# A change to a kernel

A Trainium2 kernel in Tile. Each change is traced through the code before it is run; then its result is given, and at the end why.

## The inputs

From the reference program:

~~~python
D_MODEL = 2048
BATCH = 1
SEQ = 256
DEPTH = 1
HEAD_DIM = 128
MOBA_HEADS = 8
MOBA_BLOCK = 256
MOBA_TOPK = 3
DSA_HEADS = 8
IDX_HEADS = 16
IDX_DIM = 64
DSA_TOPK_MAX = 256
D_FF = 4 * D_MODEL
ROPE_THETA = 10000.0
Q_CHUNK = 32
RMS_EPS = 1e-6
MOBA_W = MOBA_HEADS * HEAD_DIM
DSA_W = DSA_HEADS * HEAD_DIM
IN_SIZES = (3 * MOBA_W, 3 * DSA_W, IDX_HEADS * IDX_DIM, IDX_DIM, IDX_HEADS, D_MODEL, D_MODEL)
D_IN = 3 * MOBA_W + 3 * DSA_W + IDX_HEADS * IDX_DIM + IDX_DIM + IDX_HEADS + 2 * D_MODEL
kernel_name = 'hybrid_moba_dsa_gated_block'
_drawn_inputs = setup_inputs
def setup_inputs(seed: int = 0) -> dict:
    key = jax.random.key(seed)
    ks = jax.random.split(key, 16)
    f32 = jnp.float32
    def nrm(k, shape, fan_in, mult=1.0):
        return jax.random.normal(k, shape, f32) * (mult * fan_in ** -0.5)
    def gain(k):
        return 1.0 + 0.02 * jax.random.normal(k, (DEPTH, D_MODEL), f32)
    return {
        'x': jax.random.normal(ks[0], (BATCH, SEQ, D_MODEL), f32),
        'c': jax.random.normal(ks[1], (BATCH, D_MODEL), f32),
        'w_ada': nrm(ks[2], (DEPTH, D_MODEL, 6 * D_MODEL), D_MODEL),
        'b_ada': 0.02 * jax.random.normal(ks[3], (DEPTH, 6 * D_MODEL), f32),
        'g_pre_mix': gain(ks[4]),
        'g_post_mix': gain(ks[5]),
        'w_in': nrm(ks[6], (DEPTH, D_MODEL, D_IN), D_MODEL),
        'w_moba_out': nrm(ks[7], (DEPTH, MOBA_W, D_MODEL), MOBA_W),
        'w_dsa_out': nrm(ks[8], (DEPTH, DSA_W, D_MODEL), DSA_W),
        'w_o': nrm(ks[9], (DEPTH, D_MODEL, D_MODEL), D_MODEL),
        'g_pre_ffn': gain(ks[10]),
        'g_post_ffn': gain(ks[11]),
        'w_ff1': nrm(ks[12], (DEPTH, D_MODEL, D_FF), D_MODEL),
        'w_ff2': nrm(ks[13], (DEPTH, D_FF, D_MODEL), D_FF),
    }
def setup_inputs(seed=0):
    import zlib
    import numpy as np
    out = dict(_drawn_inputs(seed))
    spreads = {}
    factors = {'g_post_mix': 5.017, 'g_pre_ffn': 19.365, 'g_post_ffn': 22.533}
    for name, (base, spread) in spreads.items():
        noise = np.random.default_rng([zlib.crc32(name.encode()), seed]).standard_normal(out[name].shape)
        drawn = base * np.exp(spread * noise) if base else spread * noise
        out[name] = __import__('jax').numpy.asarray(drawn.astype(out[name].dtype))
    for name, factor in factors.items():
        out[name] = (out[name] * factor).astype(out[name].dtype)
    return out
~~~

## The kernel

This version passes the check below. Lines that stand in the diff are not repeated here, as marked.

~~~python
from contextlib import ExitStack
import numpy as np
import concourse.bass as bass
import concourse.tile as tile
from concourse import mybir
from concourse._compat import with_exitstack
F32 = mybir.dt.float32
F32R = mybir.dt.float32r
I32 = mybir.dt.int32
AF = mybir.ActivationFunctionType
ALU = mybir.AluOpType
AX = mybir.AxisListType
P = 128
D = 2048
T = 256
# ... lines 16 to 21 stand in the diff
IH = 16
ID = 64
DFF = 4 * D
TOPK = 64
EPS = 1e-6
NEG = -1e30
GONE = -3e38
MOBA0, DSA0, QI0 = 0, 3072, 6144
GA0, GB0 = 7248, 9296
IDXW = 368
COL = {f"{a}{n}{i}": c + s * NH * HD + i * CW for a, c in (("m", MOBA0), ("d", DSA0))
       for s, n in enumerate("qkv") for i in range(2)}
IQ = ["iq0", "iq1", "iq2"]
SWEPT = ["mq0", "mk0", "mq1", "mk1", "mv0", "mv1", "dq0", "dk0", "dq1", "dk1"]
WHOLE = [COL[n] for n in ("dv0", "dv1")] + [g + n * CW for g in (GA0, GB0) for n in range(NC)]
# ... lines 37 to 43 stand in the diff
    return IDXW if name in IQ else CW
def sweep():
    names = IQ + SWEPT
    done = dict.fromkeys(names, 0)
    out = [(s, k) for k in range(FIRST) for s in ("sc", "sh")]
    here = FIRST
    seen = [FIRST] * LAG
    loaded = FIRST * H_LOAD
    worked = loaded + 3
    shift = None
    while min(done.values()) < KT:
        if here < KT and shift is None and loaded + H_LOAD + LEAD <= worked:
            out.append(("sc", here))
            shift = here
            loaded += H_LOAD
        usable = seen[-LAG]
        n = next((n for n in names if done[n] < usable), None)
        if n is None:
            n = "none"
            worked = max(worked, loaded + 1)
        elif usable < KT:
            n = max(names, key=lambda n: usable - done[n])
        if n in done:
            out.append((n, done[n], usable))
            b = (usable - done[n]) * width(n) / CW
            done[n] = usable
            loaded += W_LOAD * b
            worked = max(worked, loaded) + W_WORK * b
        if shift is not None:
            out.append(("sh", shift))
            here = shift + 1
            shift = None
        seen.append(here)
    return out
def sweep_units():
    return [(v[0], k, min(4, v[2] - k)) for v in sweep() if len(v) == 3 for k in range(v[1], v[2], 4)]
def column(name):
    return QI0 + IQ.index(name) * IDXW if name in IQ else COL[name]
def constants():
    out = np.zeros((P, C_END), np.float32)
    out[:, C_ID:C_ID + P] = np.eye(P, dtype=np.float32)
    p = np.arange(P)
    for t, c0, w in ((0, 0, P), (1, P, T)):
        out[:, C_MASK + c0:C_MASK + c0 + w] = np.where(np.arange(w)[None] <= (t * P + p)[:, None], 0.0, NEG)
    for half, c, s in ((HD // 2, C_COS, C_SIN), (ID // 2, C_COSI, C_SINI)):
        inv = np.power(10000.0, (-np.arange(half, dtype=np.float32) / np.float32(half)).astype(np.float64))
        ang = np.arange(T, dtype=np.float32)[:, None] * inv.astype(np.float32)[None]
        for t in range(NT):
            a = ang[t * P:(t + 1) * P]
            out[:, c + t * half:c + (t + 1) * half] = np.cos(a)
            out[:, s + 2 * t * half:s + (2 * t + 1) * half] = -np.sin(a)
            out[:, s + (2 * t + 1) * half:s + (2 * t + 2) * half] = np.sin(a)
    return out
def unit(w, c, k0, j, cw):
    return w[k0 * P:(k0 + j) * P, c:c + cw].reshape(j, P, cw).transpose(1, 0, 2).reshape(-1)
def win_units():
    units = [(column(n), k, j, width(n)) for n, k, j in sweep_units()]
# ... lines 101 to 106 stand in the diff
    return np.concatenate([unit(w, *u) for u in units])
@with_exitstack
def tile_layer(ctx: ExitStack, tc: tile.TileContext, xT, x, c, ada, bT, gT, consts,
               w_in, w_moba, w_dsa, w_o, w_ff1, w_ff2, out):
    nc = tc.nc
    V, S, G, TE = nc.vector, nc.scalar, nc.gpsimd, nc.tensor
    PSUM = bass.MemoryType.PSUM
# ... lines 114 to 125 stand in the diff
        return cp.tile([P, NT, CW], F32, name=name, tag=i)
# ... lines 127 to 142 stand in the diff
    items = []
    ready = set()
    later = {}
    at = [0]
    def defer(fn, n=1):
        later.setdefault(at[0] + n, []).append(fn)
    def load(item, dram, off, n):
        item["w"] = raw()
# ... lines 151 to 160 stand in the diff
            src = item["w"][:, b0 * cw:b0 * cw + n]
            S.copy(wh[:, :n], src)
            V.tensor_tensor(wl[:, :n], src, wh[:, :n].bitcast(F32), ALU.subtract)
# ... lines 164 to 200 stand in the diff
    nc.gpsimd.dma_start(con[:, :P], consts[:, :P])
    b_sb = cp.tile([P, 6 * KT], F32, name="b_sb")
    nc.gpsimd.dma_start(b_sb, bT)
    g_sb = cp.tile([P, 4, KT], F32, name="g_sb")
    nc.gpsimd.dma_start(g_sb, gT)
    for sec in (1, 4):
        V.tensor_scalar(b_sb[:, sec * KT:(sec + 1) * KT], b_sb[:, sec * KT:(sec + 1) * KT], 1.0, None, ALU.add)
    ident = con[:, C_ID:C_ID + P]
    mask = con[:, C_MASK:C_MASK + 3 * P]
    cB = cp.tile([P, D], F32, name="cB")
    for n in range(NC):
        sg = tmpt("sg")[0:1, :]
        cn = c_row[:, n * CW:(n + 1) * CW]
        S.activation(sg, cn, AF.Sigmoid)
        V.tensor_tensor(sg, sg, cn, ALU.mult)
        ps = bank(("tp", "sc")[n % 2], "psc")
        TE.matmul(ps, ones[0:1, :], sg, start=True, stop=True)
        S.copy(cB[:, n * CW:(n + 1) * CW], ps)
    mod = cp.tile([P, 6 * KT], F32, name="mod")
    def ada_item(sec, k, post=None):
        i = sec * KT + k
        it = {}
        def dot():
            w = it["w"]
            V.scalar_tensor_tensor(w, w, 1.0, cB, ALU.mult, ALU.mult, accum_out=mod[:, i:i + 1])
            if post:
                post()
        it.update(load=lambda: load(it, ada, i * P * D, D), split=dot, mm=None)
        return it
    def columns(dst, sec, k0, j):
        V.tensor_tensor(dst, mod[:, sec * KT + k0:sec * KT + k0 + j], b_sb[:, sec * KT + k0:sec * KT + k0 + j], ALU.add)
# ... lines 232 to 238 stand in the diff
            V.tensor_tensor(sq[:, 0:4], sq[:, 0:4], sq[:, 4 * h:4 * h + 4], ALU.add)
    for h in (2, 1):
        V.tensor_tensor(sq[:, 0:h], sq[:, 0:h], sq[:, h:2 * h], ALU.add)
    pss = bank("tp", "pss")
    for t in range(NT):
        TE.matmul(pss[:, t:t + 1], sq[:, 0, t * P:(t + 1) * P], ones[:, 0:1], start=True, stop=True)
    rc = rsqrt_mean(pss[:, :NT], NT, "rx")
    rd = tmpt("rd")
    for t in range(NT):
        V.tensor_scalar(rd[:, t * P:(t + 1) * P], ident, rc[:, t:t + 1], None, ALU.mult)
    prx = bank("sc", "prx")
# ... lines 250 to 257 stand in the diff
        scales(sc, 1, k, 1, 0)
        columns(sh, 0, k, 1)
# ... lines 260 to 289 stand in the diff
        if name == "sc":
            items.append(ada_item(1, k0))
            continue
# ... lines 293 to 300 stand in the diff
            items.append(dict(load=lambda: nc.sync.dma_start(con[:, P:], consts[:, P:]), split=lambda: None, mm=None))
    def rope_piece(xv, nh, half, c, s, t, eng):
        cos = con[:, c + t * half:c + (t + 1) * half]
        sin = con[:, s + 2 * t * half:s + 2 * (t + 1) * half].rearrange("p (b e) -> p b e", b=2)
        x3 = xv.rearrange("p (h e) -> p h e", e=half)
        x4 = xv.rearrange("p (h b e) -> p h b e", b=2, e=half)
        b = tmpt("rb")[:, :nh * 2 * half]
        b4 = b.rearrange("p (h b e) -> p h b e", b=2, e=half)
        for e in range(2):
            eng.tensor_tensor(b4[:, :, e, :], x4[:, :, 1 - e, :],
                              sin[:, e, None, :].to_broadcast([P, nh, half]), ALU.mult)
        eng.tensor_tensor(x3, x3, cos[:, None, :].to_broadcast([P, 2 * nh, half]), ALU.mult)
        eng.tensor_tensor(xv, xv, b, ALU.add)
    KI, WI = IH * ID, IH * ID + ID
    BLK = ((0, 0, P), (1, P, T))
    score = cp.tile([P, 3 * P], F32, name="score")
    maskD = cp.tile([P, 3 * P], F32, name="maskD")
    def indexer():
        while "iq2" not in ready:
            yield
        for t in range(NT):
            for h0, hn in ((0, 8), (8, 8), (16, 1)):
                rope_piece(iq[:, t, h0 * ID:(h0 + hn) * ID], hn, ID // 2, C_COSI, C_SINI, t, V)
                if hn > 1:
                    yield
        kk2 = tmpt("kk2")[:, :NT * 2 * ID].rearrange("p (t s e) -> p t s e", t=NT, s=2)
        for s in range(2):
# ... lines 328 to 334 stand in the diff
            TE.transpose(ps[:, t * P:(t + 1) * P], kk2[:, t].rearrange("p s e -> p (s e)"), ident)
        S.copy(iT[:, 8], ps[:, :T])
        for hp in range(0, IH // 2, 2):
            ps = bank("tp", "pti")
            for a in range(2):
                for t in range(NT):
                    TE.transpose(ps[:, (2 * a + t) * P:(2 * a + t + 1) * P],
                                 iq[:, t, (hp + a) * P:(hp + a + 1) * P], ident)
            S.copy(iT[:, hp:hp + 2], ps.rearrange("p (a t) -> p a t", a=2))
            yield
        ready.add("iqT")
        for h in range(IH):
            b0 = (h % 2) * ID
            ps = bank("sc", "psi")
            for t, c0, w in BLK:
                TE.matmul(ps[:, c0:c0 + w], iT[b0:b0 + ID, h // 2, t * P:(t + 1) * P],
                          iT[b0:b0 + ID, 8, :w], start=True, stop=True)
            rel = tmpt("rel")
            S.activation(rel[:, :3 * P], ps[:, :3 * P], AF.Relu)
            for t, c0, w in BLK:
                r, sc = rel[:, c0:c0 + w], score[:, c0:c0 + w]
                if h == 0:
                    V.tensor_scalar(sc, r, wi[:, t, h:h + 1], None, ALU.mult)
                else:
                    V.scalar_tensor_tensor(sc, r, wi[:, t, h:h + 1], sc, ALU.mult, ALU.add)
            if h % 2:
                yield
    def topk():
        V.tensor_tensor(score, score, mask, ALU.add)
        for r in range(TOPK // 8):
            for t, c0, w in BLK:
                m8 = sm.tile([P, 8], F32, name="m8", tag="m8")
                V.max(m8, score[:, c0:c0 + w])
                V.match_replace(score[:, c0:c0 + w], m8, score[:, c0:c0 + w], GONE)
            if r % 2:
                yield
        V.tensor_scalar(maskD, score, GONE, NEG, ALU.not_equal, ALU.mult)
        V.tensor_tensor(maskD, maskD, mask, ALU.add)
    SCALE = HD ** -0.5
    o_acts = {}
    def heads(pre, msk, o0):
        st = {}
        def q_and_k(h):
            ps = bank("tp", "ptq")
            hc = slice((h % 4) * HD, (h % 4 + 1) * HD)
            for a, n in enumerate("qk"):
                for t in range(NT):
                    TE.transpose(ps[:, (2 * a + t) * P:(2 * a + t + 1) * P], proj[f"{pre}{n}{h // 4}"][:, t, hc], ident)
            st[h] = tmpt("qk")
            S.copy(st[h], ps)
            ready.add(f"{pre}T{h}")
        def scores(h):
            qk = st[h].rearrange("p (a t) -> p a t", a=2)
            ps = bank("sc", "pss")
            for t, c0, w in BLK:
                TE.matmul(ps[:, c0:c0 + w], qk[:, 0, t * P:(t + 1) * P], qk[:, 1, :w], start=True, stop=True)
            e = tmpt("e")
            m = sm.tile([P, 6], F32, name="st", tag="st")
            V.scalar_tensor_tensor(e[:, :3 * P], ps[:, :3 * P], SCALE, msk, ALU.mult, ALU.add)
            for t, c0, w in BLK:
                V.tensor_reduce(m[:, t:t + 1], e[:, c0:c0 + w], op=ALU.max, axis=AX.X)
            V.tensor_scalar(m[:, 0:2], m[:, 0:2], -1.0, None, ALU.mult)
            for t, c0, w in BLK:
                S.activation(e[:, c0:c0 + w], e[:, c0:c0 + w], AF.Exp, bias=m[:, t:t + 1], scale=1.0,
                             accum_out=m[:, 2 + t:3 + t])
            V.reciprocal(m[:, 4:6], m[:, 2:4])
            for t, c0, w in BLK:
                S.mul(e[:, c0:c0 + w], e[:, c0:c0 + w], m[:, 4 + t:5 + t])
            st[h] = e
        def turned(h):
            ps = bank("tp", "ptp")
            for i in range(3):
                TE.transpose(ps[:, i * P:(i + 1) * P], st[h][:, i * P:(i + 1) * P], ident)
            st[h] = tmpt("pT")
# ... lines 409 to 424 stand in the diff
                while f"{pre}v{(i - 3) // 4}" not in ready:
                    yield
                values(i - 3)
            if 2 <= i < NH + 2:
                turned(i - 2)
            if 1 <= i < NH + 1:
                scores(i - 1)
            if i < NH:
                q_and_k(i)
            yield
    def dsa_rope():
        for n in ("dq0", "dk0", "dq1", "dk1"):
            while n not in ready:
                yield
            for t in range(NT):
                rope_piece(proj[n][:, t], 4, HD // 2, C_COS, C_SIN, t, V)
                yield
    def together(*gens):
        gens = list(gens)
        while gens:
            for g in list(gens):
                if next(g, "end") == "end":
                    gens.remove(g)
            if gens:
                yield
    def beside():
        yield from indexer()
        yield from together(topk(), heads("m", mask, 0), dsa_rope())
        yield from heads("d", maskD, NH)
    side = beside()
    def tick():
        return next(side, "end") != "end"
    def need(flag):
        while flag not in ready:
# ... lines 459 to 479 stand in the diff
        for i, m in enumerate(main):
            while done < len(extra) and done < len(extra) * (i + 1) / (span * len(main)):
                out.append(extra[done])
                done += 1
            out.append(m)
        return out + extra[done:]
# ... lines 486 to 492 stand in the diff
        col = sm.tile([P, KT], F32, name="gcol", tag="gcol", bufs=1)
        columns(col, sec, 0, KT)
        V.tensor_tensor(col, col, g_sb[:, g], ALU.mult)
        for n in range(NC):
            diag = tmpt("diag")
            for i in range(4):
                V.tensor_scalar(diag[:, i * P:(i + 1) * P], ident, col[:, 4 * n + i:4 * n + i + 1], None, ALU.mult)
            ps = bank("tp", "pg")
            TE.matmul(ps, ones, diag, start=True, stop=True)
            S.copy(dsts[n], ps)
    def make_g1():
        need("iqT")
        G1["t"] = cp.tile([P, D], F32, name="G1", tag="p_iq")
        gate_rows(2, 2, [G1["t"][:, n * CW:(n + 1) * CW] for n in range(NC)])
    s2 = cp.tile([P, 2, KT], F32, name="s2")
    def make_s2():
        scales(s2[:, 0], 4, 0, KT, 1)
        columns(s2[:, 1], 3, 0, KT)
    rest = ([ada_item(2, k, make_g1 if k == KT - 1 else None) for k in range(KT)]
            + [ada_item(4, k) for k in range(KT)]
            + [ada_item(3, k, make_s2 if k == KT - 1 else None) for k in range(KT)])
    main = items[B0:]
# ... lines 515 to 531 stand in the diff
        need("mO7")
        if not y_acts:
# ... lines 534 to 555 stand in the diff
                        nc.gpsimd.dma_start(xn[:, t], x[t * P:(t + 1) * P, i * CW:(i + 1) * CW])
                    xr.append(xn)
        return post
# ... lines 559 to 661 stand in the diff
            continue
        it["mm"]()
        for fn in later.pop(at[0], []):
# ... lines 665 to 679 stand in the diff
    from concourse.bass_utils import run_bass_kernel_spmd
    x0 = np.asarray(x)[0]
    arrays = {
        "xT": x0.T.reshape(KT, P, T).transpose(1, 0, 2),
        "x": x0,
        "c": np.asarray(c),
        "ada": np.asarray(w_ada)[0].T.reshape(-1),
        "bT": np.asarray(b_ada)[0].reshape(6 * KT, P).T,
        "gT": np.stack([np.asarray(g)[0].reshape(KT, P).T for g in (g_pre_mix, g_pre_ffn, g_post_mix, g_post_ffn)], 1),
        "consts": constants(),
        "w_in": blocks(np.asarray(w_in)[0], win_units()),
# ... lines 691 to 697 stand in the diff
    nc = bacc.Bacc("TRN2", target_bir_lowering=False, num_devices=1)
    args = [nc.dram_tensor(n, a.shape, mybir.dt.from_np(a.dtype), kind="ExternalInput").ap()
            for n, a in arrays.items()]
    out = nc.dram_tensor("out_y", (T, D), F32, kind="ExternalOutput").ap()
    with tile.TileContext(nc) as tc:
        tile_layer(tc, *args, out)
    r = run_bass_kernel_spmd(nc, [arrays], core_ids=[0])
    return r.results[0]["out_y"].reshape(1, T, D)
~~~

## The check

Each version is built for the chip and then run in the instruction-level simulator with its race detector on. The run must end, and the outputs must be finite and agree with the reference within bounds. A version can fail by a data race, a semaphore race, a deadlock, NaN or inf, wrong values, a read of memory that it has not written, or a refusal by the build. The simulator fills memory that was never written with NaN and refuses most reads of bytes that still belong to an earlier tile. Tile gives a tile its slot at its first write; tiles of one tag take their slots in the order in which the code first writes them, while other ready work may be reordered; a deadlock over slots is found when the kernel is built.

## Change 1, to the kernel above

~~~diff
--- before.py
+++ after.py
@@ -16,6 +16,7 @@
 NT = T // P
 KT = D // P
 CW = 512
+CH = 256
 NC = D // CW
 NH = 8
 HD = 128
@@ -37,7 +38,7 @@
 SLOT = dict(mq0="p0", mk0="p1", mq1="p2", mk1="p3", dq0="p4", dk0="p5", dq1="p6", dk1="p7", mv0="p8", mv1="p9",
             dv0="p0", dv1="p1")
 GATE_SLOTS = ["p2", "p3", "p8", "p9", "p4", "p5", "p0", "p6"]
-WH, WL, ADA_B, EV = 4, 3, 32, "pool"
+RAW, WH, WL, TMP, ADA_B, EV = 4, 4, 4, 6, 32, "pool"
 FIRST, LEAD, LAG, H_LOAD, W_LOAD, W_WORK = 2, 3.0, 2, 5.8, 0.75, 1.296
 C_ID, C_MASK, C_COS, C_SIN, C_COSI, C_SINI, C_END = 0, 128, 512, 640, 896, 960, 1088
 def width(name):
@@ -101,6 +102,8 @@
     return units + [(c, 4 * u, 4, CW) for c in WHOLE for u in range(4)]
 def plain_units(kt, nc=NC):
     return [(n * CW, 4 * u, 4, CW) for n in range(nc) for u in range(kt // 4)]
+def ff1_units():
+    return [(n * CH, 8 * u, 8, CH) for n in range(DFF // CH) for u in range(2)]
 def ff2_units():
     return [(n * CW, 16 * q + 4 * u, 4, CW) for q in range(4) for n in range(NC) for u in range(4)]
 def blocks(w, units):
@@ -114,12 +117,12 @@
     cp = ctx.enter_context(tc.tile_pool(name="cp", bufs=1))
     act = ctx.enter_context(tc.tile_pool(name="act", bufs=2))
     ring = ctx.enter_context(tc.tile_pool(name="ring", bufs=4))
-    tmp = ctx.enter_context(tc.tile_pool(name="tmp", bufs=7))
+    tmp = ctx.enter_context(tc.tile_pool(name="tmp", bufs=TMP))
     sm = ctx.enter_context(tc.tile_pool(name="sm", bufs=4))
     pm = ctx.enter_context(tc.tile_pool(name="pm", bufs=2, space=PSUM))
     pt = ctx.enter_context(tc.tile_pool(name="pt", bufs=2, space=PSUM))
     def raw():
-        return ring.tile([P, 4 * CW], F32, name="w", tag="w", bufs=4)
+        return ring.tile([P, 4 * CW], F32, name="w", tag="w", bufs=RAW)
     def tmpt(name):
         return tmp.tile([P, CW], F32, name=name, tag="tmp")
     def slot(i, name):
@@ -127,16 +130,22 @@
     def bank(tag, name):
         return pt.tile([P, CW], F32, name=name, tag=tag)
     def rsqrt_mean(ss, n, name):
-        a, q, r = (sm.tile([P, n], F32, name=f"{name}{i}", tag=f"r{i}{n}") for i in "aqr")
+        a = sm.tile([P, 3, n], F32, name=f"{name}a", tag=f"ra{n}")
+        q, r = (sm.tile([P, n], F32, name=f"{name}{i}", tag=f"r{i}{n}") for i in "qr")
         ri = r.bitcast(I32)
-        V.tensor_scalar(a, ss, 1.0 / D, EPS, ALU.mult, ALU.add)
-        V.tensor_scalar(ri, a.bitcast(I32), 1, None, ALU.logical_shift_right)
+        V.tensor_scalar(a[:, 0], ss, 1.0 / D, EPS, ALU.mult, ALU.add)
+        V.tensor_scalar(ri, a[:, 0].bitcast(I32), 1, None, ALU.logical_shift_right)
         V.tensor_scalar(ri, ri, -1.0, float(0x5f3759df), ALU.mult, ALU.add)
-        for _ in range(4):
-            V.tensor_tensor(q, r, r, ALU.mult)
-            V.tensor_tensor(q, q, a, ALU.mult)
-            V.tensor_scalar(q, q, -0.5, 1.5, ALU.mult, ALU.add)
-            V.tensor_tensor(r, r, q, ALU.mult)
+        for i in (1, 2):
+            V.tensor_scalar(a[:, i], a[:, 0], 0.25 ** i, None, ALU.mult)
+        for i in range(3):
+            if n == 1:
+                V.tensor_scalar(q, r, a[:, i], r, ALU.mult, ALU.mult)
+            else:
+                V.tensor_tensor(q, r, a[:, i], ALU.mult)
+                V.tensor_tensor(q, q, r, ALU.mult)
+            V.scalar_tensor_tensor(r, q, -3.0, r, ALU.add, ALU.mult)
+        V.tensor_scalar(r, r, -0.125, None, ALU.mult)
         return r
     ones = cp.tile([P, P], F32, name="ones")
     V.memset(ones, 1.0)
@@ -151,10 +160,9 @@
         nc.sync.dma_start(item["w"][:, :n], dram[off:off + P * n].rearrange("(p f) -> p f", p=P))
     def split(item, cw, nb):
         item["parts"] = []
-        for h in range(2):
-            b0, b1 = 2 * h, min(nb, 2 * h + 2)
-            if b0 >= b1:
-                break
+        half = 2 * CW // cw
+        for b0 in range(0, nb, half):
+            b1 = min(nb, b0 + half)
             n = (b1 - b0) * cw
             wh = ring.tile([P, 2 * CW], F32R, name="wh", tag="wh", bufs=WH)
             wl = ring.tile([P, 2 * CW], F32R, name="wl", tag="wl", bufs=WL)
@@ -164,37 +172,73 @@
             for b in range(b0, b1):
                 s = (b - b0) * cw
                 item["parts"].append((wh[:, s:s + cw], wl[:, s:s + cw]))
-    def products(ps, acts, k0, parts, cw, first, last):
-        ah, al = acts
+    def products(ps, a, k0, parts, cw, first, last, ts=range(NT)):
         for i, (h, l) in enumerate(parts):
             f, e = first and i == 0, last and i == len(parts) - 1
-            for t in range(NT):
-                a = ah[:, k0 + i, t * P:(t + 1) * P]
-                b = al[:, k0 + i, t * P:(t + 1) * P]
-                TE.matmul(ps[t][:, :cw], a, h, start=f, stop=False)
-                TE.matmul(ps[t][:, :cw], a, l, start=False, stop=False)
-                TE.matmul(ps[t][:, :cw], b, h, start=False, stop=e)
+            for t in ts:
+                hi, lo = (a[:, k0 + i, p, t * P:(t + 1) * P] for p in range(2))
+                TE.matmul(ps[t][:, :cw], hi, h, start=f, stop=False)
+                TE.matmul(ps[t][:, :cw], hi, l, start=False, stop=False)
+                TE.matmul(ps[t][:, :cw], lo, h, start=False, stop=e)
     def pair():
         return [pm.tile([P, CW], F32, name=f"ps{t}", tag=f"ps{t}") for t in range(NT)]
-    def chunk(dram, off, acts, k0, kt, cw, post, pre=None):
+    def chunk(dram, off, acts, k0, kt, cw, post, pre=None, by_t=False):
         st = {}
-        for k in range(0, kt, 4):
+        its = []
+        def mm(i):
+            k, it = 4 * i, its[i]
+            if i == 0:
+                if pre:
+                    pre()
+                st["ps"] = pair()
+            if by_t and i >= len(its) - 2:
+                if i == len(its) - 2:
+                    return
+                for t in range(NT):
+                    products(st["ps"], acts(), k0 + k - 4, its[-2]["parts"], cw, False, False, (t,))
+                    products(st["ps"], acts(), k0 + k, it["parts"], cw, False, True, (t,))
+                    post(t, st["ps"][t])
+                return
+            products(st["ps"], acts(), k0 + k, it["parts"], cw, i == 0, i == len(its) - 1)
+            if i == len(its) - 1:
+                for t in range(NT):
+                    post(t, st["ps"][t])
+        for i, k in enumerate(range(0, kt, 4)):
             it = {}
             j = min(4, kt - k)
-            def mm(it=it, k=k, j=j):
-                if k == 0:
-                    if pre:
-                        pre()
-                    st["ps"] = pair()
-                products(st["ps"], acts(), k0 + k, it["parts"], cw, k == 0, k + j == kt)
-                if k + j == kt:
-                    post(st["ps"])
             it.update(load=lambda it=it, k=k, j=j: load(it, dram, off + k * P * cw, j * cw),
-                      split=lambda it=it, j=j: split(it, cw, j), mm=mm)
-            items.append(it)
+                      split=lambda it=it, j=j: split(it, cw, j), mm=lambda i=i: mm(i),
+                      alone=by_t and k + 4 >= kt)
+            its.append(it)
+        items.extend(its)
+    def turned_chunk(dram, off, acts, post, by_t=False):
+        st = {}
+        its = []
+        def mm(u):
+            if u == 0:
+                st["ps"] = pair()
+            ps, a = st["ps"], acts()
+            for ts in ([(0, 1), (1, 2)] if by_t and u == 0 else [(0, 2)]):
+                tk = slice(ts[0] * P, ts[1] * P)
+                for i, (h, l) in enumerate(its[u]["parts"]):
+                    k = 8 * u + i
+                    for b in range(2):
+                        o = ps[b].rearrange("p (s t) -> p s t", s=2)
+                        bc = slice(b * P, (b + 1) * P)
+                        TE.matmul(o[:, :, tk], h[:, bc], a[:, k, :, tk], start=k == 0, stop=False)
+                        TE.matmul(o[:, 0, tk], l[:, bc], a[:, k, 0, tk], start=False, stop=k == KT - 1)
+            if u == 1:
+                post(ps)
+        for u in range(2):
+            it = {}
+            it.update(load=lambda it=it, u=u: load(it, dram, off + u * P * 4 * CW, 4 * CW),
+                      split=lambda it=it: split(it, CH, 8), mm=lambda u=u: mm(u))
+            its.append(it)
+        items.extend(its)
     c_row = raw()[0:1, :]
     nc.sync.dma_start(c_row, c)
-    xt = act.tile([P, KT, T], F32, name="xt", tag="actH")
+    xs = act.tile([P, 2, KT, T], F32, name="xs", tag="act")
+    xt, sq = xs[:, 0], xs[:, 1]
     for h in range(4):
         nc.sync.dma_start(xt[:, 4 * h:4 * h + 4], xT[:, 4 * h:4 * h + 4])
     con = cp.tile([P, C_END], F32, name="con")
@@ -232,7 +276,6 @@
     def scales(dst, sec, k0, j, g):
         columns(dst, sec, k0, j)
         V.tensor_tensor(dst, dst, g_sb[:, g, k0:k0 + j], ALU.mult)
-    sq = act.tile([P, KT, T], F32, name="sq", tag="actL")
     for h in range(4):
         S.activation(sq[:, 4 * h:4 * h + 4], xt[:, 4 * h:4 * h + 4], AF.Square)
         if h:
@@ -250,8 +293,9 @@
     TE.matmul(prx[:, :T], ones, rd[:, :T], start=True, stop=True)
     rx = cp.tile([P, T], F32, name="rx")
     S.copy(rx, prx[:, :T])
-    h1H = act.tile([P, KT, T], F32R, name="h1H", tag="actH")
-    h1L = act.tile([P, KT, T], F32R, name="h1L", tag="actL")
+    def act_tile(name):
+        return act.tile([P, KT, 2, T], F32R, name=name, tag="act")
+    h1 = act_tile("h1")
     s1 = cp.tile([P, 2, KT], F32, name="s1")
     def h_block(k):
         sc, sh = s1[:, 0, k:k + 1], s1[:, 1, k:k + 1]
@@ -260,30 +304,29 @@
         hf = tmpt("hf")[:, :T]
         V.scalar_tensor_tensor(hf, xt[:, k], sc, rx, ALU.mult, ALU.mult)
         V.tensor_scalar(hf, hf, sh, None, ALU.add)
-        S.copy(h1H[:, k], hf)
-        V.tensor_tensor(h1L[:, k], hf, h1H[:, k].bitcast(F32), ALU.subtract)
+        S.copy(h1[:, k, 0], hf)
+        V.tensor_tensor(h1[:, k, 1], hf, h1[:, k, 0].bitcast(F32), ALU.subtract)
     proj = {n: slot(SLOT[n], f"p_{n}") for n in SWEPT}
     iq = cp.tile([P, NT, 3 * IDXW], F32, name="p_iq", tag="p_iq")
-    def evict(name, first, last, ps):
+    def evict(name, first, last, t, ps):
         cw = width(name)
-        for t in range(NT):
-            if name in IQ:
-                dst = iq[:, t, IQ.index(name) * IDXW:(IQ.index(name) + 1) * IDXW]
-            else:
-                dst = proj[name][:, t]
-            if first:
-                S.copy(dst, ps[t][:, :cw])
-            elif t == 0 or EV == "dve":
-                V.tensor_tensor(dst, ps[t][:, :cw], dst, ALU.add)
-            else:
-                part = tmpt("part")[:, :cw]
-                S.copy(part, ps[t][:, :cw])
-                G.tensor_tensor(dst, part, dst, ALU.add)
+        if name in IQ:
+            dst = iq[:, t, IQ.index(name) * IDXW:(IQ.index(name) + 1) * IDXW]
+        else:
+            dst = proj[name][:, t]
+        if first:
+            S.copy(dst, ps[:, :cw])
+        elif t == 0 or EV == "dve":
+            V.tensor_tensor(dst, ps[:, :cw], dst, ALU.add)
+        else:
+            part = tmpt("part")[:, :cw]
+            S.copy(part, ps[:, :cw])
+            G.tensor_tensor(dst, part, dst, ALU.add)
         if last:
-            ready.add(name)
+            if t == NT - 1:
+                ready.add(name)
             if name in ("mq0", "mk0", "mq1", "mk1"):
-                for t in range(NT):
-                    rope_piece(proj[name][:, t], 4, HD // 2, C_COS, C_SIN, t, G)
+                rope_piece(dst, 4, HD // 2, C_COS, C_SIN, t, G)
     off = 0
     tables = False
     for name, k0, *k1 in sweep():
@@ -293,8 +336,8 @@
         if name == "sh":
             items.append(ada_item(0, k0, lambda k=k0: h_block(k)))
             continue
-        chunk(w_in, off, lambda: (h1H, h1L), k0, k1[0] - k0, width(name),
-              lambda ps, a=(name, k0 == 0, k1[0] == KT): evict(*a, ps))
+        chunk(w_in, off, lambda: h1, k0, k1[0] - k0, width(name),
+              lambda t, ps, a=(name, k0 == 0, k1[0] == KT): evict(*a, t, ps))
         off += P * (k1[0] - k0) * width(name)
         if not tables:
             tables = True
@@ -328,7 +371,7 @@
             V.tensor_copy(kk2[:, :, s], iq[:, :, KI:KI + ID])
         wi = sm.tile([P, NT, IH], F32, name="wi", tag="wi", bufs=1)
         V.tensor_scalar(wi, iq[:, :, WI:WI + IH], (ID ** -0.5) * (IH ** -0.5), None, ALU.mult)
-        iT = act.tile([P, KT, T], F32, name="iT", tag="actL")
+        iT = sq
         yield
         ps = bank("tp", "ptk")
         for t in range(NT):
@@ -409,16 +452,16 @@
             S.copy(st[h][:, :3 * P], ps[:, :3 * P])
         def values(h):
             if not o_acts:
-                o_acts["H"] = act.tile([P, 2 * NH, T], F32R, name="oH", tag="actH")
-                o_acts["L"] = act.tile([P, 2 * NH, T], F32R, name="oL", tag="actL")
+                o_acts["o"] = act_tile("o")
             pT = st.pop(h)
             v = proj[f"{pre}v{h // 4}"]
             hc = slice((h % 4) * HD, (h % 4 + 1) * HD)
             po = bank("sc", "po")
             TE.matmul(po[:, :T], v[:, 0, hc], pT[:, :T], start=True, stop=False)
             TE.matmul(po[:, P:T], v[:, 1, hc], pT[:, T:T + P], start=False, stop=True)
-            S.copy(o_acts["H"][:, o0 + h], po[:, :T])
-            V.tensor_tensor(o_acts["L"][:, o0 + h], po[:, :T], o_acts["H"][:, o0 + h].bitcast(F32), ALU.subtract)
+            o = o_acts["o"]
+            S.copy(o[:, o0 + h, 0], po[:, :T])
+            V.tensor_tensor(o[:, o0 + h, 1], po[:, :T], o[:, o0 + h, 0].bitcast(F32), ALU.subtract)
             ready.add(f"{pre}O{h}")
         for i in range(NH + 3):
             if i >= 3:
@@ -459,21 +502,21 @@
             assert tick(), flag
     gates = []
     def keep_v(name):
-        def post(ps):
+        def post(t, ps):
             need("mT3")
-            proj[name] = slot(SLOT[name], f"p_{name}")
-            for t in range(NT):
-                S.copy(proj[name][:, t], ps[t])
-            ready.add(name)
+            if t == 0:
+                proj[name] = slot(SLOT[name], f"p_{name}")
+            S.copy(proj[name][:, t], ps)
+            if t == NT - 1:
+                ready.add(name)
         return post
     GATE_NEED = ["mT7", "mT7", "mO3", "mO7", "dT3", "dT3", "dO3", "dT7"]
     def keep_gate(i):
-        def post(ps):
-            need(GATE_NEED[i])
-            g = slot(GATE_SLOTS[i], "gate")
-            for t in range(NT):
-                S.copy(g[:, t], ps[t])
-            gates.append(g)
+        def post(t, ps):
+            if t == 0:
+                need(GATE_NEED[i])
+                gates.append(slot(GATE_SLOTS[i], "gate"))
+            S.copy(gates[i][:, t], ps)
         return post
     def merged(main, extra, span=1.0):
         out, done = [], 0
@@ -486,7 +529,7 @@
     B0 = len(items)
     for i in range(len(WHOLE)):
         post = keep_v(("dv0", "dv1")[i]) if i < 2 else keep_gate(i - 2)
-        chunk(w_in, off, lambda: (h1H, h1L), 0, KT, CW, post)
+        chunk(w_in, off, lambda: h1, 0, KT, CW, post)
         off += P * KT * CW
     G1 = {}
     def gate_rows(sec, g, dsts):
@@ -515,17 +558,14 @@
     items[B0:] = merged(main, rest[:ADA_B])
     rest = rest[ADA_B:]
     y_acts = {}
-    def transposed(src, t, k0, acts):
+    def turned_to(src, t, k0, a):
         ps = bank("tp", "ptt")
         for i in range(4):
             TE.transpose(ps[:, i * P:(i + 1) * P], src[:, i * P:(i + 1) * P], ident)
         p3 = ps.rearrange("p (k t) -> p k t", k=4)
-        h = acts["H"][:, k0:k0 + 4, t * P:(t + 1) * P]
+        h, l = (a[:, k0:k0 + 4, p, t * P:(t + 1) * P] for p in range(2))
         S.copy(h, p3)
-        V.tensor_tensor(acts["L"][:, k0:k0 + 4, t * P:(t + 1) * P], p3, h.bitcast(F32), ALU.subtract)
-    def pair_acts(d, name):
-        for p in "HL":
-            d[p] = act.tile([P, KT, T], F32R, name=f"{name}{p}", tag=f"act{p}")
+        V.tensor_tensor(l, p3, h.bitcast(F32), ALU.subtract)
     C0 = len(items)
     ub = {}
     def moba_pre():
@@ -534,22 +574,20 @@
             need("dO7")
             for g in gates:
                 S.activation(g, g, AF.Sigmoid)
-            pair_acts(y_acts, "y")
+            y_acts["y"] = act_tile("y")
     def moba_post(n):
-        def post(ps):
-            for t in range(NT):
-                ub[n, t] = tmpt("u")
-                V.tensor_tensor(ub[n, t], ps[t], gates[n][:, t], ALU.mult)
+        def post(t, ps):
+            ub[n, t] = tmpt("u")
+            V.tensor_tensor(ub[n, t], ps, gates[n][:, t], ALU.mult)
         return post
     def dsa_post(n):
-        def post(ps):
-            us = [ub.pop((n, t)) for t in range(NT)]
-            for t in range(NT):
-                v = tmpt("v")
-                V.tensor_tensor(v, ps[t], gates[NC + n][:, t], ALU.mult)
-                V.tensor_tensor(us[t], us[t], v, ALU.add)
-            defer(lambda: [transposed(us[t], t, 4 * n, y_acts) for t in range(NT)])
-            if n == 0:
+        def post(t, ps):
+            u = ub.pop((n, t))
+            v = tmpt("v")
+            V.tensor_tensor(v, ps, gates[NC + n][:, t], ALU.mult)
+            V.tensor_tensor(u, u, v, ALU.add)
+            defer(lambda: turned_to(u, t, 4 * n, y_acts["y"]))
+            if n == 0 and t == NT - 1:
                 for i, s in enumerate(("p1", "p7", "p2", "p4")):
                     xn = slot(s, "xr")
                     for t in range(NT):
@@ -559,103 +597,112 @@
     xr = []
     for n in range(NC):
         o = n * 2 * P * 4 * CW
-        chunk(w_moba, o, lambda: (o_acts["H"], o_acts["L"]), 0, NH, CW, moba_post(n), moba_pre)
-        chunk(w_dsa, o, lambda: (o_acts["H"], o_acts["L"]), NH, NH, CW, dsa_post(n))
+        chunk(w_moba, o, lambda: o_acts["o"], 0, NH, CW, moba_post(n), moba_pre)
+        chunk(w_dsa, o, lambda: o_acts["o"], NH, NH, CW, dsa_post(n))
     ss = cp.tile([P, 3, NT, NC], F32, name="ss")
     yg = []
     def wo_post(n):
-        def post(ps):
-            y = slot(("p3", "p5", "p8", "p0")[n], "yg")
-            yg.append(y)
-            for t in range(NT):
-                j = tmpt("junk")
-                S.activation(j, ps[t], AF.Square, accum_out=ss[:, 0, t, n:n + 1])
-                V.tensor_tensor(y[:, t], ps[t], G1["t"][:, n * CW:(n + 1) * CW], ALU.mult)
+        def post(t, ps):
+            if t == 0:
+                yg.append(slot(("p3", "p5", "p8", "p0")[n], "yg"))
+            S.activation(tmpt("junk"), ps, AF.Square, accum_out=ss[:, 0, t, n:n + 1])
+            V.tensor_tensor(yg[n][:, t], ps, G1["t"][:, n * CW:(n + 1) * CW], ALU.mult)
             if n == NC - 1:
-                between()
+                between(t)
         return post
     for n in range(NC):
-        chunk(w_o, n * 4 * P * 4 * CW, lambda: (y_acts["H"], y_acts["L"]), 0, KT, CW, wo_post(n))
+        chunk(w_o, n * 4 * P * 4 * CW, lambda: y_acts["y"], 0, KT, CW, wo_post(n), by_t=n == NC - 1)
     main = items[C0:]
     items[C0:] = merged(main, rest, 0.9)
     def norm(i, t):
         s = sm.tile([P, 1], F32, name="nrm", tag="nrm")
         V.tensor_reduce(s, ss[:, i, t], op=ALU.add, axis=AX.X)
         return rsqrt_mean(s, 1, "n")
-    h2 = {}
-    def between():
-        pair_acts(h2, "h2")
-        for t in range(NT):
-            r = norm(0, t)
-            for n in range(NC):
-                V.scalar_tensor_tensor(xr[n][:, t], yg[n][:, t], r, xr[n][:, t], ALU.mult, ALU.add)
-                j = tmpt("junk")
-                S.activation(j, xr[n][:, t], AF.Square, accum_out=ss[:, 1, t, n:n + 1])
-        r2 = [norm(1, t) for t in range(NT)]
+    h2 = []
+    def between(t):
+        if t == 0:
+            h2.append(act_tile("h2"))
+        tk = slice(t * P, (t + 1) * P)
+        r = norm(0, t)
         for n in range(NC):
-            hn = [tmpt("hn") for t in range(NT)]
-            for t in range(NT):
-                V.tensor_scalar(hn[t], xr[n][:, t], r2[t], None, ALU.mult)
-            for i in range(0, 4, 2):
-                ps = bank("tp", "pth")
-                for a in range(2):
-                    for t in range(NT):
-                        TE.transpose(ps[:, (2 * a + t) * P:(2 * a + t + 1) * P],
-                                     hn[t][:, (i + a) * P:(i + a + 1) * P], ident)
-                for a in range(2):
-                    k = 4 * n + i + a
-                    hf = tmpt("hf2")
-                    V.tensor_scalar(hf[:, :T], ps[:, a * T:(a + 1) * T], s2[:, 0, k:k + 1], s2[:, 1, k:k + 1],
-                                    ALU.mult, ALU.add)
-                    S.copy(h2["H"][:, k], hf[:, :T])
-                    V.tensor_tensor(h2["L"][:, k], hf[:, :T], h2["H"][:, k].bitcast(F32), ALU.subtract)
+            V.scalar_tensor_tensor(xr[n][:, t], yg[n][:, t], r, xr[n][:, t], ALU.mult, ALU.add)
+            S.activation(tmpt("junk"), xr[n][:, t], AF.Square, accum_out=ss[:, 1, t, n:n + 1])
+        r2 = norm(1, t)
+        for n in range(NC):
+            hn = tmpt("hn")
+            S.mul(hn, xr[n][:, t], r2)
+            ps = bank("tp", "pth")
+            for i in range(4):
+                TE.transpose(ps[:, i * P:(i + 1) * P], hn[:, i * P:(i + 1) * P], ident)
+            hf = tmpt("hf2")
+            for i in range(4):
+                k, c = 4 * n + i, slice(i * P, (i + 1) * P)
+                V.tensor_scalar(hf[:, c], ps[:, c], s2[:, 0, k:k + 1], s2[:, 1, k:k + 1], ALU.mult, ALU.add)
+            h, l = (h2[0][:, 4 * n:4 * n + 4, p, tk] for p in range(2))
+            hf = hf.rearrange("p (k t) -> p k t", k=4)
+            S.copy(h, hf)
+            G.tensor_tensor(l, hf, h.bitcast(F32), ALU.subtract)
     G2 = []
     def make_g2():
         G2.extend(slot(s, "G2") for s in ("p8", "p0"))
         gate_rows(5, 3, [G2[n // 2][:, n % 2] for n in range(NC)])
     M0 = len(items)
     y2 = []
-    f_acts = {}
+    f_act = {}
     def ff1_post(n):
         def post(ps):
             if n == 0:
-                pair_acts(f_acts, "f")
-            f = dict(f_acts)
-            rs = []
-            for t in range(NT):
-                r = tmpt("relu")
-                S.activation(r, ps[t], AF.Relu)
-                V.scalar_tensor_tensor(r, ps[t], 0.0, r, ALU.max, ALU.mult)
-                rs.append(r)
-            defer(lambda: [transposed(rs[t], t, 4 * n, f) for t in range(NT)])
+                f_act["f"] = act_tile("f")
+            f = f_act["f"]
+            r = tmpt("relu")
+            r3 = r.rearrange("p (b t) -> p b t", b=2)
+            for b in range(2):
+                S.copy(r3[:, b], ps[b][:, T:])
+                V.tensor_tensor(r3[:, b], ps[b][:, :T], r3[:, b], ALU.add)
+            V.scalar_tensor_tensor(r, r, 0.0, r, ALU.max, ALU.mult)
+            h, l = (f[:, 2 * n:2 * n + 2, p] for p in range(2))
+            S.copy(h, r3)
+            V.tensor_tensor(l, r3, h.bitcast(F32), ALU.subtract)
         return post
     def ff2_post(q, n):
-        def post(ps):
+        def post(t, ps):
+            if q == 0 and t == 0:
+                y2.append(slot(("p9", "p6", "p3", "p5")[n], "y2"))
+            y = y2[n][:, t]
             if q == 0:
-                y2.append(slot(("p9", "p6", "p3", "p5")[n], "y2"))
-            for t in range(NT):
-                if q == 0:
-                    S.copy(y2[n][:, t], ps[t])
-                else:
-                    V.tensor_tensor(y2[n][:, t], ps[t], y2[n][:, t], ALU.add)
-                if q == 3:
-                    j = tmpt("junk")
-                    S.activation(j, y2[n][:, t], AF.Square, accum_out=ss[:, 2, t, n:n + 1])
-                    V.tensor_tensor(y2[n][:, t], y2[n][:, t], G2[n // 2][:, n % 2], ALU.mult)
+                S.copy(y, ps)
+            else:
+                V.tensor_tensor(y, ps, y, ALU.add)
+            if q == 3:
+                S.activation(tmpt("junk"), y, AF.Square, accum_out=ss[:, 2, t, n:n + 1])
+                V.tensor_tensor(y, y, G2[n // 2][:, n % 2], ALU.mult)
+                if n == NC - 1:
+                    finish(t)
         return post
+    def finish(t):
+        r = norm(2, t)
+        for n in range(NC):
+            o, y = xr[n][:, t], y2[n][:, t]
+            if n == 1:
+                S.mul(y, y, r)
+                G.tensor_tensor(o, y, o, ALU.add)
+            else:
+                V.scalar_tensor_tensor(o, y, r, o, ALU.mult, ALU.add)
+            nc.sync.dma_start(out[t * P:(t + 1) * P, n * CW:(n + 1) * CW], o)
     for q in range(4):
+        for n in range(2 * NC):
+            turned_chunk(w_ff1, (q * 2 * NC + n) * 2 * P * 4 * CW, lambda: h2[0], ff1_post(n), q == 0 and n == 0)
         for n in range(NC):
-            chunk(w_ff1, (q * NC + n) * 4 * P * 4 * CW, lambda: (h2["H"], h2["L"]), 0, KT, CW, ff1_post(n))
-        for n in range(NC):
-            chunk(w_ff2, (q * NC + n) * 4 * P * 4 * CW, lambda: (f_acts["H"], f_acts["L"]), 0, KT, CW, ff2_post(q, n))
+            chunk(w_ff2, (q * NC + n) * 4 * P * 4 * CW, lambda: f_act["f"], 0, KT, CW, ff2_post(q, n),
+                  by_t=q == 3 and n == NC - 1)
     main = items[M0:]
     items[M0:] = merged(main, [ada_item(5, k, make_g2 if k == KT - 1 else None) for k in range(KT)], 0.5)
     loads = splits = 0
     for i, it in enumerate(items):
-        while loads < min(len(items), i + 3):
+        while loads < min(len(items), i + RAW):
             items[loads]["load"]()
             loads += 1
-        while splits < min(len(items), i + 2):
+        while splits < min(len(items), i + (1 if it.get("alone") else 2)):
             items[splits]["split"]()
             splits += 1
         if it["mm"] is None:
@@ -665,15 +712,6 @@
             fn()
         tick()
         at[0] += 1
-    for t in range(NT):
-        r = norm(2, t)
-        for n in range(NC):
-            if t == 0:
-                V.scalar_tensor_tensor(xr[n][:, t], y2[n][:, t], r, xr[n][:, t], ALU.mult, ALU.add)
-            else:
-                S.mul(y2[n][:, t], y2[n][:, t], r)
-                G.tensor_tensor(xr[n][:, t], y2[n][:, t], xr[n][:, t], ALU.add)
-            nc.sync.dma_start(out[t * P:(t + 1) * P, n * CW:(n + 1) * CW], xr[n][:, t])
 def kernel(x, c, w_ada, b_ada, g_pre_mix, g_post_mix, w_in, w_moba_out, w_dsa_out, w_o,
            g_pre_ffn, g_post_ffn, w_ff1, w_ff2):
     import concourse.bacc as bacc
@@ -691,7 +729,7 @@
         "w_moba": blocks(np.asarray(w_moba_out)[0], plain_units(NH)),
         "w_dsa": blocks(np.asarray(w_dsa_out)[0], plain_units(NH)),
         "w_o": blocks(np.asarray(w_o)[0], plain_units(KT)),
-        "w_ff1": blocks(np.asarray(w_ff1)[0], plain_units(KT, DFF // CW)),
+        "w_ff1": blocks(np.asarray(w_ff1)[0], ff1_units()),
         "w_ff2": blocks(np.asarray(w_ff2)[0], ff2_units()),
     }
     arrays = {f"in_{n}": np.ascontiguousarray(a) for n, a in arrays.items()}
~~~

### Trace

1. Hunks in order.
 - Constants: `CH = 256`; `RAW, WH, WL, TMP = 4, 4, 4, 6`. Tag `wl` goes from 3 to 4 buffers, `tmp` from 7 to 6.
 - `ff1_units`: w_ff1 packed as 256-column units of 8 k-blocks.
 - `rsqrt_mean`: three scaled Newton steps, `a` now [P,3,n].
 - `split`: half size becomes `2 * CW // cw`.
 - `products`/`chunk`: one act tile with hi/lo inside, `by_t`, `alone`.
 - `turned_chunk`: new, banks `ps0`/`ps1` hold feature halves b, with columns (s t).
 - `xs`, `act_tile`: tags actH/actL merge into `act`, 2 slots of 32 KiB; `iT = sq`.
 - `evict`, `keep_v`, `keep_gate`, `between` and the post functions other than `ff1_post` run per t.
 - `ff1_post` evicts without transposes; `finish` replaces the tail loop.
 - Main loop: loads reach i+4, splits shorten at `alone` items.

2. Newton step. With r = s·y and the three a values a, a/4, a/16, one trip computes r·(r²aᵢ−3). The exact step is y(3−a·y²)/2, so each trip gives −2 times it. After trip one r = −2y₁, and r²·a/4 = a·y₁². After trip two r = 4y₂, and r²·a/16 = a·y₂². After three r = −8y₃, and `-0.125` restores y₃. `a[:, i]` for 1 and 2 is written before the loop. The form closes; three steps from the bit seed are ample.

3. Packing. Unit (n, u) of `ff1_units` has 8·128·256 = P·2048 elements. `turned_chunk` loads at `off + u * P * 4 * CW`, and chunk stride is 2·P·2048. Per q there are 8 chunks of 256 columns, so q covers 2048 features, k-blocks 16q to 16q+15, as `ff2_units` expects. `split(it, CH, 8)` has half = 4, giving two pieces of 1024 columns, exactly one `wh` tile each. For cw 368 half = 2, 736 columns. This closes.

4. Ring slots. Item i allocates 2 `wh` and 2 `wl` at most; splits run one item ahead, so 4 of each are live. With `by_t`, mm at len−2 returns without reading its parts. At the last item `alone` limits splits to i+1, so the pieces of len−2 and last (4 in all) are read before the next split. If an ada item lies between them, its i+2 reaches only the last item. `w`: load(i+3) takes the slot of i−1, whose split or dot is already emitted. No cycle.

5. Act slots. xs takes one, h1 the other. `o` takes the xs slot: xt is last read by the final `h_block`, and `iT` by the indexer scores, both emitted before `values` since `beside` runs the indexer first and it waits for iq2. y takes h1's slot after the gates; h2 takes o's; f takes y's after the last w_o products. In `between(0)` h2 is created after w_dsa has consumed o. `iT` writes only `xs[:, 1]`, whose squares were consumed by the `pss` path. Closes.

6. `tmp` at 6. Across a yield the heads hold qk, e and pT, three tiles; `rb`, `rel` and `part` are released locally. In the w_moba/w_dsa part two u tiles are held, plus v, and `defer` runs one mm item later, before the next moba post two items on. The lambda captures the local `u` and `t` of one post call, so it is bound correctly; the inner `for t` in the n == 0 branch rebinds t only when it is already NT−1 and ends at NT−1. Closes.

7. Space, in bytes per partition from printed lines. p0–p9 40960; p_iq 8832; cB 8192; con 4352; score and maskD 3072; ones 512; b_sb 384; mod 384; g_sb 256; rx 1024; s1, s2 256; ss 96: 68320. act 65536, w 32768, wh 16384, wl 16384, tmp 12288 bring 211680. The sm tags give 672 unpadded (212352) or 1344 if every buffer is padded to 32 bytes (213024). The Trainium skill's SBUF page gives about 208 KiB usable, 212992 at that round number. The total straddles it depending on padding, and the limit is stated only approximately. This remains an open risk, not a finding.

8. `turned_chunk` operands. `h[:, bc]` is 128 columns stationary; `a[:, k, :, tk]` is [128, 2, 256] moving, 512 columns, exactly one bank. `l` multiplies only `a[:, k, 0, tk]` into s = 0. `ff1_post` adds column halves 0:256 and 256:512, with one PSUM input per instruction. `S.copy` reads ACT-side and the V add waits on r3, so no two PSUM inputs. G ops in `between` read SBUF `hf` and h2, legal for that engine.

9. Does the start flag survive the t split? For q = 0, n = 0, `by_t` is true, so u = 0 runs `[(0, 1), (1, 2)]`. First pass, tk = 0:128:
 - k=0: `start=k == 0` clears the bank's bits and writes columns 0:128 and 256:384 of ps[b].
 - k=1..7: start False, accumulate. Those columns then hold the sum over k=0..7 with bits set.

 Second pass, tk = 128:256:
 - k=0: start is True again on the same ps[b]. The Trainium skill's PSUM page states that this clears the written bits over the whole 2 KiB bank in the touched quadrants, not merely over the output columns. Bits of 0:128 and 256:384 go clear, data stays.
 - k=1..7: touches only columns 128:256 and 384:512, so the first half's bits stay clear.

10. Does anything set them again before the next accumulation? u = 1 runs `[(0, 2)]`, k=8, start False, over all 512 columns. Where the bit is set (t=1 half) it adds; where it is clear (t=0 half) it overwrites. The k=0..7 sums for tokens 0..127 are lost. k=9..15 then accumulate on k=8 only. Both b banks are affected, so features 0..255 for tokens 0..127 use half the contraction. Nothing is unwritten, so values stay finite.

11. Is the loss visible? The wrong values pass relu² into `f[:, 0:2]`, are multiplied by w_ff2 and added into y2. They are 256 of 8192 features, about 3% of the energy, with errors of the order of the values themselves; y2 for those tokens shifts by roughly 0.15 relative. `g_post_ffn` is scaled by 22.533, so the normalised branch is not small in the output. The error is far above rounding.

12. Same pattern elsewhere? `chunk` with `by_t` splits t over separate tiles `ps[t]`, and its start is at i == 0, before the split pair. `values` starts once over `po[:, :T]`. `scores` and `pss` have no later accumulation after another start. Later turned chunks pass `by_t` false and use one start per bank. Only the first chunk fails.

13. Ranking. The bit clear in step 9 follows from TensorE's in-order matmuls and holds on every schedule. The space total in step 7 would be met earlier, at build, but is undecided within padding. No race or slot cycle was found. The forecast is finite wrong outputs for the first 128 tokens.

Verdict before the run: it gives wrong values (chance of passing: 7 in 100).

### Result

The version was refused by the build.

~~~text
ValueError: Not enough space for pool "sm" with 1.3125 kb per partition, max_allocated=0 in MemoryType.SB. There was 1.125 kb per partition left
  Pool allocated at kernel.py:121
  line 741, in kernel: tile_layer(tc, *args, out)
~~~

## Trying a fix

The message puts pool `sm` at 1.3125 kb (1344 bytes) with 1.125 kb (1152) left, so 192 bytes are missing. Nine printed tags have 4 buffers, each padded to 32 bytes: `ra`, `rq`, `rr` for n = 1 and n = 2, `m8`, `st`, `nrm`, making 1152. `wi` adds 128, `gcol` 64: the padded total of step 7. Space ran out because `RAW, WH, WL, TMP` gives `wl` a fourth 4096-byte buffer while `tmp` drops only one of 2048. A repair needs 192 bytes without shrinking those rings. `rsqrt_mean` runs once with n = `NT`, so its three tags need one buffer each, freeing 288. The build stopped before the second fault, steps 9 and 10: the second `start` clears the first half's bits. It must start once per bank.

~~~diff
--- before.py
+++ after.py
@@ -131,6 +131,7 @@
         return pt.tile([P, CW], F32, name=name, tag=tag)
     def rsqrt_mean(ss, n, name):
-        a = sm.tile([P, 3, n], F32, name=f"{name}a", tag=f"ra{n}")
-        q, r = (sm.tile([P, n], F32, name=f"{name}{i}", tag=f"r{i}{n}") for i in "qr")
+        nb = 4 if n == 1 else 1
+        a = sm.tile([P, 3, n], F32, name=f"{name}a", tag=f"ra{n}", bufs=nb)
+        q, r = (sm.tile([P, n], F32, name=f"{name}{i}", tag=f"r{i}{n}", bufs=nb) for i in "qr")
         ri = r.bitcast(I32)
         V.tensor_scalar(a[:, 0], ss, 1.0 / D, EPS, ALU.mult, ALU.add)
@@ -226,5 +227,5 @@
                         o = ps[b].rearrange("p (s t) -> p s t", s=2)
                         bc = slice(b * P, (b + 1) * P)
-                        TE.matmul(o[:, :, tk], h[:, bc], a[:, k, :, tk], start=k == 0, stop=False)
+                        TE.matmul(o[:, :, tk], h[:, bc], a[:, k, :, tk], start=k == 0 and ts[0] == 0, stop=False)
                         TE.matmul(o[:, 0, tk], l[:, bc], a[:, k, 0, tk], start=False, stop=k == KT - 1)
             if u == 1:
~~~

Pool `sm` falls from 1344 to 1056 bytes, 96 below the 1152 left. The single buffers cannot block, since each n = 2 tag is allocated once. In the split unit, the first pass starts each bank; the second pass finds its own columns' bits clear, overwrites at k = 0 and then adds, and u = 1 adds to both halves. The remaining risks are the checker's handling of an unstarted first write and a slot or ordering fault that the early refusal hid. Chance of passing: 77 in 100.

The patched version passed the check.

The run confirms that the patched version fits and that its values agree with the reference; it was not run on a chip. The patch cures both faults and adds no order: the rings and the t split stay. It gives up only spare buffers of three tags whose printed call comes once. No run had the buffer hunk without the `start` hunk, so the fault that the `start` hunk should prevent is not shown.

## Why change 1 failed

The build must fit every pool into one partition, each small tile counted at a multiple of 32 bytes. The kernel before the change had slack for this: `sm` has the same size in both, since `[P, 3, n]` still fits 32 bytes, and the net growth of 2048 cuts 3200 bytes left to 1152.

The second fault follows from the Trainium skill's PSUM page: a starting matmul clears the written bits of the whole bank in the quadrants it touches, so of two groups open at once in one bank and quadrant, on disjoint columns, only the first matmul issued there may start; the page's other way on trn2 is to write zeros first and start none. Before the change `products` started each `ps[t]` once, in a tile of its own.

On a chip. The build refuses this version, so no program exists and nothing reaches a chip.

The trace in hindsight. Step 7 went wrong. It computed the exact pool size, 1344, then wrote "padded to 32 bytes (213024)" as only one possibility and closed with "an open risk, not a finding". The message's size for the pool is the padded one, so 672 does not apply. Against the step's own limit of 212992, the padded total is already 32 over.

The message implies a limit of 211680 + 1152 = 212832 by the trace's sum, 160 lower than assumed; the printed code does not explain those 160 bytes. The step also never compared with the kernel before the change, which passed.

Step 13 then ranked the later fault first although it said the space total "would be met earlier, at build". Steps 9 and 10 agree with the Trainium skill's PSUM page, and the patched version's condition on `ts[0]` fits them, but no run shows the wrong values.

To carry over. When a change alters buffer counts and the SBUF total comes near the limit, add every pool with each small tile padded to 32 bytes and compare the net growth with the old slack. A build refusal ranks ahead of any wrong value.
